# A change to a kernel

A Trainium2 kernel in Tile. Each change is traced through the code before it is run; then its result is given, and at the end why.

## The inputs

From the reference program:

~~~python
D_MODEL = 1024
BATCH = 1
SEQ = 512
DEPTH = 1
N_META = 16
CHUNK = 64
META_PAD = (-N_META) % CHUNK
DN_HEADS = 8
DN_DK = 128
DN_DV = 128
DN_QK = DN_HEADS * DN_DK
DN_VW = DN_HEADS * DN_DV
DN_CONV = 5
SC_WIDTH = 1024
SC_CONV = 3
D_FF = -(-8 * D_MODEL // (3 * 256)) * 256
RMS_EPS = 1e-6
L2_EPS = 1e-6
SPLIT_SIZES = [DN_QK, DN_QK, DN_VW, DN_VW, 2 * DN_HEADS, 2 * DN_HEADS,
               SC_WIDTH, SC_WIDTH, SC_WIDTH, D_MODEL, D_MODEL]
W_IN_COLS = sum(SPLIT_SIZES)
SPLIT_POINTS = list(np.cumsum(SPLIT_SIZES)[:-1].tolist())
DEPTH_2 = 2
EPS_RMS = 1e-6
EPS_LN = 1e-5
W_CONV = D_MODEL
CONV_K = 31
W_POOL = D_MODEL
POOL_WINDOWS = (2, 4, 8, 16)
POOL_GROUPS = len(POOL_WINDOWS)
POOL_GW = W_POOL // POOL_GROUPS
W_EVEN_IN = 3 * W_CONV + 2 * W_POOL
W_EVEN_MIX = W_CONV + W_POOL
LRU_HEADS = 12
LRU_HD = 128
W_LRU = LRU_HEADS * LRU_HD
LRU_CONV_K = 4
LRU_C = 8.0
N_EVEN = (DEPTH_2 + 1) // 2
N_ODD = DEPTH_2 // 2
_drawn_inputs = setup_inputs
def setup_inputs(seed=0):
    out = dict(first_inputs(seed))
    for name, value in second_inputs(seed + 1).items():
        if name != "x":
            out[name + "_2"] = value
    return out
def setup_inputs(seed=0):
    import zlib
    import numpy as np
    out = dict(_drawn_inputs(seed))
    spreads = {}
    factors = {'dn_norm_w': 7.421,
     'norm2_w': 3.879,
     'norm_even_2': 4.611,
     'conv_a_b_2': 8.0,
     'ln_a_g_2': 8.0,
     'ln_a_b_2': 33.067,
     'pool_b_2': 8.0,
     'norm_odd_2': 6.127,
     'b_rg_2': 64.0,
     'b_ig_2': 47.006,
     'final_norm_2': 7.984,
     'conv_c_b_2': 8.0}
    for name, (base, spread) in spreads.items():
        noise = np.random.default_rng([zlib.crc32(name.encode()), seed]).standard_normal(out[name].shape)
        drawn = base * np.exp(spread * noise) if base else spread * noise
        out[name] = __import__('jax').numpy.asarray(drawn.astype(out[name].dtype))
    for name, factor in factors.items():
        out[name] = (out[name] * factor).astype(out[name].dtype)
    return out
~~~

## The kernel

This version passes the check below. Parts that the changes do not touch are left out, as marked.

~~~python
from contextlib import ExitStack
import concourse.bass as bass
import concourse.tile as tile
from concourse import mybir
from concourse._compat import with_exitstack
F32 = mybir.dt.float32
F32R = mybir.dt.float32r
AF = mybir.ActivationFunctionType
ALU = mybir.AluOpType
ADD, SUB, MUL, MIN, MAX = ALU.add, ALU.subtract, ALU.mult, ALU.min, ALU.max
NT = 512
NM = 16
T = NT + NM
D = 1024
KD = 8
DFF = 2816
NFF = DFF // 128
NH = 8
LRU = 12
BIG = 1.0e30
NEG = -1.0e4
WIN = {"q": 0, "k": 8, "v": 16, "z": 24, "sb": 32, "sc": 40, "sx": 48, "ga": 56, "gb": 64, "ba": 72}
PCOLS = {}
# ... lines 24 to 32 left out
NPAR = _off
CCOLS = {}
_off = 0
for _n, _w in [("id", 128), ("tu", 128), ("tl", 128), ("one", 128), ("mf", 128), ("mb", 128),
               ("mm", 32), ("hm", 2), ("sel", 16), ("qs", 2), ("pfix", 4 * 16), ("zz", 1)]:
    CCOLS[_n] = _off
    _off += _w
NCON = _off
NSLOT = 67
PW = dict(norm=4, bc=6, tr=4, mask=4, lt=6, piv=0.9, asm=8, l32=5, l64=5, ms=4, chunk=9, fin=6)
HIP = 100
LAG = 3
POOL_CONV = (0, 3)
CONV = ((0, (0, 3)), (13, (1, 4, 6)), (24, (2, 5, 7)))
TAP, FILL = 1.5, 207
@with_exitstack
def tile_kernel(ctx, tc, x_in, par_in, con_in, w_in, w_dn, w_sc, w_out, w_gu, w_down,
                w_ine, w_pool, w_ok, w_oa, w_ob, w_ino, w_ri, w_ok2, w_om2, out, dbg=None):
    nc = tc.nc
    V, S, G, PE = nc.vector, nc.scalar, nc.gpsimd, nc.tensor
    dbg = dbg or {}
    cp = ctx.enter_context(tc.tile_pool(name="cp", bufs=1))
    wp = ctx.enter_context(tc.tile_pool(name="wp", bufs=3))
    gp = ctx.enter_context(tc.tile_pool(name="gp", bufs=1))
    dr = ctx.enter_context(tc.tile_pool(name="dr", bufs=1, space=bass.MemoryType.DRAM))
    pm = ctx.enter_context(tc.tile_pool(name="pm", bufs=4, space=bass.MemoryType.PSUM))
    par = cp.tile([128, NPAR], F32, name="par")
    con = cp.tile([128, NCON], F32, name="con")
    nc.scalar.dma_start(par, par_in)
    nc.scalar.dma_start(con, con_in)
    def pcol(n, i=0, w=1):
        o = PCOLS[n] + i
        return par[:, o:o + w]
    def cons(n, w, o=0):
        o += CCOLS[n]
        return con[:, o:o + w]
# ... lines 69 to 72 left out
    eps = cp.tile([128, 4], F32, name="eps")
# ... lines 74 to 77 left out
    def dump(name, ap):
        if name in dbg:
            nc.gpsimd.dma_start(dbg[name], ap)
    def hi():
        return tc.high_priority(offset=HIP)
    def slot(nm, n=NT, dt=F32):
        return gp.tile([128, T], dt, tag="g", name=nm, bufs=NSLOT)[:, :n]
    def slot3(nm, a, b, dt=F32):
        return slot(nm, a * b, dt).rearrange("p (a b) -> p a b", a=a)
    def small(nm, n):
        return gp.tile([128, 256], F32, tag="sm", name=nm, bufs=8)[:, :n]
    def small3(nm, a, b):
        return small(nm, a * b).rearrange("p (a b) -> p a b", a=a)
    def stat(nm, n=NT):
        return gp.tile([128, T], F32, tag="bc", name=nm, bufs=4)[:, :n]
    def pair(nm, n=NT):
        return slot(nm + "h", n, F32R), slot(nm + "l", n, F32R)
    def bank(nm="mm"):
        return pm.tile([128, 512], F32, tag="mm", name=nm, bufs=MMB[0])
    MMB = [4]
    last_w = [None]
    whe = [S]
    def wload(src, n, tags=("wh", "wl"), bufs=2):
        with hi():
            raw = wp.tile([128, 1024], F32, tag="wr", name="wr", bufs=4)
            last_w[0] = nc.sync.dma_start(raw[:, :n], src)
            wh = wp.tile([128, 1024], F32R, tag=tags[0], name="wh", bufs=bufs)
            wl = wp.tile([128, 1024], F32R, tag=tags[1], name="wl", bufs=bufs)
            if whe[0] is S:
                S.copy(wh[:, :n], raw[:, :n])
            else:
                V.tensor_copy(wh[:, :n], raw[:, :n])
            G.tensor_tensor(wl[:, :n], raw[:, :n], wh[:, :n].bitcast(F32), SUB)
        return wh, wl
    def mm3(ps, wt, o, xh, xl, first, last):
        wh, wl = wt
        PE.matmul(ps, wh[:, o:o + 128], xh, start=first, stop=False)
        PE.matmul(ps, wh[:, o:o + 128], xl, start=False, stop=False)
        PE.matmul(ps, wl[:, o:o + 128], xh, start=False, stop=last)
    def split(src, pr, eng=S):
        if eng is S:
            S.copy(pr[0], src)
        else:
            V.tensor_copy(pr[0], src)
        V.tensor_tensor(pr[1], src, pr[0].bitcast(F32), SUB)
    def evac(dst, p, R):
        with hi():
            V.tensor_tensor(dst, p, R, MUL)
    def dense(units, xs):
        ps = bank()
        nk = sum(k for _, k in units)
        i = 0
        for src, k in units:
            wt = wload(src, k * 128)
            for j in range(k):
                xh, xl = xs(i)
                mm3(ps, wt, j * 128, xh, xl, i == 0, i == nk - 1)
                i += 1
        return ps
    hx = [None] * KD
    def hxs(i):
        return hx[i]
    def hxx(i):
        h, l = hx[i]
        return h[:, NM:T], l[:, NM:T]
    def norm_in(k, src, gcol, n, eng=S):
        hx[k] = pair("hx", n)
        if eng is S:
            S.activation(hx[k][0], src, AF.Copy, scale=gcol)
        else:
            V.tensor_scalar(hx[k][0], src, gcol, None, MUL)
        V.scalar_tensor_tensor(hx[k][1], src, gcol, hx[k][0].bitcast(F32), MUL, SUB)
    lc = cp.tile([128, LRU], F32, name="lc")
    lt_ = cp.tile([128, LRU], F32, name="lt_")
# ... lines 152 to 157 left out
    lc2 = cp.tile([128, LRU], F32, name="lc2")
    V.tensor_scalar(lc2, lc, 2.0, None, MUL)
    yb_d = dr.tile([8, 128, NT], F32, name="yb_d")
    gr_d = dr.tile([16, NT], F32, name="gr_d")
    gm_d = dr.tile([8, NM], F32, name="gm_d")
    bm_d = dr.tile([8, NM], F32, name="bm_d")
    c1 = ExitStack()
    pd = c1.enter_context(tc.tile_pool(name="pd", bufs=4, space=bass.MemoryType.PSUM))
    def dbank(nm):
        return pd.tile([128, 512], F32, tag="dn", name=nm)
    R1 = cp.tile([128, T], F32, name="R1")
# ... lines 169 to 175 left out
    for k in range(KD):
# ... lines 177 to 180 left out
        else:
            sq = slot("sq", T)
            S.activation(sq, hr, AF.Square)
            V.tensor_tensor(acc, acc, sq, ADD)
    def proj(blk, pieces, wt=None, mk=None):
        wh, wl = wt or wload(w_in[blk], 1024)
        pss = [(mk or bank)("mm") for _ in pieces]
        for j in range(KD):
            h, l = hx[j]
            o = j * 128
            for p, (a, n) in zip(pss, pieces):
                PE.matmul(p[:, :n], wh[:, o:o + 128], h[:, a:a + n], start=(j == 0), stop=False)
                PE.matmul(p[:, :n], wh[:, o:o + 128], l[:, a:a + n], start=False, stop=False)
            for p, (a, n) in zip(pss, pieces):
                PE.matmul(p[:, :n], wl[:, o:o + 128], h[:, a:a + n], start=False, stop=(j == KD - 1))
        return [(p[:, :n], a, n) for p, (a, n) in zip(pss, pieces)]
    FULL = [(0, 264), (264, 264)]
    TAIL = [(14, 256), (270, 258)]
# ... lines 199 to 216 left out
    nega = cp.tile([128, 1], F32, name="nega")
# ... lines 218 to 231 left out
    beta = cp.tile([128, 4, 16], F32, name="beta")
    V.tensor_copy(beta[:, :, 0:8], gt[:, :, 64:72])
    V.tensor_copy(beta[:, :, 8:16], gt[:, :, 96:104])
    gc = cp.tile([128, 4, 16], F32, name="gc")
    gl = cp.tile([128, 4, 16], F32, name="gl")
# ... lines 237 to 244 left out
    eg = cp.tile([128, 4, 16], F32, name="eg")
    neg_eg = cp.tile([128, 4, 16], F32, name="neg_eg")
    bd = cp.tile([128, 4, 16], F32, name="bd")
# ... lines 248 to 262 left out
    grm = cp.tile([8, NM], F32, name="grm")
# ... lines 264 to 266 left out
    mcol = cp.tile([32, 3, 4], F32, name="mcol")
# ... lines 268 to 273 left out
    mrow = cp.tile([32, 128], F32, name="mrow")
    nc.sync.dma_start(mrow, gm_d.rearrange("(o h) t -> o (h t)", o=1).to_broadcast([32, 128]))
    mbd = cp.tile([32, 4], F32, name="mbd")
    V.tensor_tensor(mbd, mcol[:, 2, :], mcol[:, 0, :], SUB)
    S.activation(mbd, mbd, AF.Exp)
    V.tensor_tensor(mbd, mbd, mcol[:, 1, :], MUL)
    mbh = cp.tile([32, 2, 4], F32, name="mbh")
    for h in range(2):
        V.tensor_scalar(mbh[:, h, :], mbd, con[0:32, CCOLS["hm"] + h:CCOLS["hm"] + h + 1], None, MUL)
    def shifted(y, x, o, n, e, w):
        lo, hi_ = max(0, -(o + e)), min(n, x.shape[1] - o - e)
        V.scalar_tensor_tensor(y[:, lo:hi_], x[:, o + lo + e:o + hi_ + e], w, y[:, lo:hi_], MUL, ADD)
    def conv5(st, kind, j, h):
        cb = slot("cb", T)
        for p, a, n in proj(WIN[kind] + h, TAIL if kind == "q" else FULL):
            evac(cb[:, a:a + n], p, R1[:, a:a + n])
        o, n = (NM, NT) if kind == "q" else (0, T)
        y = slot("y", n)
        cw = {"q": 0, "k": 8, "v": 16}[kind] + h
        S.activation(y, cb[:, o:o + n], AF.Copy, scale=pcol("dnc", cw * 5 + 2))
        for i in (0, 1, 3, 4):
            shifted(y, cb, o, n, i - 2, pcol("dnc", cw * 5 + i))
        th = slot("th", n)
        S.activation(th, y, AF.Tanh, scale=0.5)
        V.scalar_tensor_tensor(y, th, 1.0, y, ADD, MUL)
        st[kind, j] = y
    def heads(hb, st):
        return [(5.4, lambda kind=kind, j=j: conv5(st, kind, j, 2 * hb + j)) for kind in "qkv" for j in range(2)]
    def delta(hb, st, zs):
        steps = []
        def add(w):
            def deco(f):
                steps.append((w, f))
                return f
            return deco
        nd = dr.tile([4, T], F32, name=f"nd{hb}")
        ld = dr.tile([65, 32, 32], F32, name=f"ld{hb}")
        dd = dr.tile([65, 32, 32], F32, name=f"dd{hb}")
        @add(PW["norm"])
        def _():
            pn = dbank("pn")
            pmn = dbank("pmn")
            i = 0
            for kind in "qk":
                for j in range(2):
                    s = st[kind, j]
                    n = NT if kind == "q" else T
                    sq = slot("sqq", n)
                    S.activation(sq, s, AF.Square)
                    sel = cons("sel", 4, 4 * i)
                    PE.matmul(pn[0:4, :], sel, sq[:, n - NT:n], start=(i == 0), stop=(i == 3))
                    if kind == "k":
                        PE.matmul(pmn[0:4, 0:NM], sel, sq[:, 0:NM], start=(j == 0), stop=(j == 1))
                    i += 1
            nr = slot("nr", T)[0:4]
            qs = con[0:4, CCOLS["qs"]:CCOLS["qs"] + 1]
            qb = con[0:4, CCOLS["qs"] + 1:CCOLS["qs"] + 2]
            S.activation(nr[:, NM:T], pn[0:4, :], AF.Sqrt, scale=qs, bias=qb)
            S.activation(nr[:, 0:NM], pmn[0:4, 0:NM], AF.Sqrt, scale=qs, bias=qb)
            V.reciprocal(nr, nr)
            nc.sync.dma_start(nd, nr)
        @add(PW["bc"])
        def _():
            for j in range(2):
                for i, kind in enumerate("qk"):
                    bc = stat("bc", T)
                    r = 2 * i + j
                    nc.sync.dma_start(bc, nd[r:r + 1, :].to_broadcast([128, T]))
                    if kind == "q":
                        V.tensor_tensor(st["q", j], st["q", j], bc[:, NM:T], MUL)
                    else:
                        V.tensor_tensor(st["k", j], st["k", j], bc, MUL)
        @add(PW["tr"])
        def _():
            km = small("km", 64).rearrange("p (a h t) -> p a h t", a=2, h=2)
            for j in range(2):
                G.tensor_copy(km[:, 0, j, :], st["k", j][:, 0:NM])
                G.tensor_copy(km[:, 1, j, :], st["v", j][:, 0:NM])
            st["km"] = km
            for j in range(2):
                for kind in "kv":
                    ps = dbank("trp")
                    for c in range(4):
                        PE.transpose(ps[:, c * 128:(c + 1) * 128],
                                     st[kind, j][:, NM + c * 128:NM + (c + 1) * 128], ident)
                    tk = slot3(kind + "tok", 4, 128)
                    S.copy(tk, ps.rearrange("p (c t) -> p c t", c=4))
                    st[kind + "t", j] = tk
            ps = dbank("trm")
            kmt = small3("kmt", 2, 128)[0:32]
            for i in range(2):
                PE.transpose(ps[0:32, i * 128:(i + 1) * 128], km[:, i].rearrange("p h t -> p (h t)"), ident)
            S.copy(kmt, ps[0:32, 0:256].rearrange("p (c t) -> p c t", c=2))
            st["kmt"] = kmt
        L, A, W = {}, {}, {}
        gbs = {}
        def load_g(j, d):
            gb = stat("gb")
            nc.sync.dma_start(gb, gr_d[8 * d + 2 * hb + j:8 * d + 2 * hb + j + 1, :].to_broadcast([128, NT]))
            gbs[j, d] = gb
        def products(j):
            kT, qT = st["k", j], st["q", j]
            pk = dbank("pk")
            pq = dbank("pq")
            for c in range(4):
                kc = kT[:, NM + c * 128:NM + (c + 1) * 128]
                PE.matmul(pk[:, c * 128:(c + 1) * 128], kc, kc, start=True, stop=True)
            for c in range(4):
                kc = kT[:, NM + c * 128:NM + (c + 1) * 128]
                PE.matmul(pq[:, c * 128:(c + 1) * 128], kc, qT[:, c * 128:(c + 1) * 128], start=True, stop=True)
            st["pk", j], st["pq", j] = pk, pq
        def masked(j, d):
            h = 8 * d + 2 * hb + j
            gb, pk, pq = gbs[j, d], st["pk", j], st["pq", j]
            E = slot3("E", 4, 128)
            for c in range(4):
                V.scalar_tensor_tensor(E[:, c, :], gb[:, c * 128:(c + 1) * 128], gc[:, c, h:h + 1],
                                       cons("mb" if d else "mf", 128), SUB, MIN)
            S.activation(E, E, AF.Exp)
            L[d, j] = slot3("L", 4, 128)
            for c in range(4):
                V.scalar_tensor_tensor(L[d, j][:, c, :], pk[:, c * 128:(c + 1) * 128], beta[:, c, h:h + 1],
                                       E[:, c, :], MUL, MUL)
            V.tensor_tensor(E, pq.rearrange("p (c t) -> p c t", c=4), E, MUL)
            A[d, j] = E
        for j in range(2):
            for d in range(2):
                @add(PW["mask"])
                def _(j=j, d=d):
                    load_g(j, d)
                    if d == 0:
                        products(j)
                    masked(j, d)
        @add(PW["lt"])
        def _():
            km = st["km"][:, 0].rearrange("p h t -> p (h t)")
            ps = dbank("pkm")
            PE.matmul(ps[0:32, 0:32], km, km, start=True, stop=True)
            Em = small("Em", 32)[0:32]
            Lm = small("Lm", 32)[0:32]
            V.scalar_tensor_tensor(Em, mrow[:, 32 * hb:32 * hb + 32], mcol[:, 0, hb:hb + 1],
                                   con[0:32, CCOLS["mm"]:CCOLS["mm"] + 32], SUB, MIN)
            S.activation(Em, Em, AF.Exp)
            V.scalar_tensor_tensor(Lm, ps[0:32, 0:32], mcol[:, 1, hb:hb + 1], Em, MUL, MUL)
            lt = slot3("lt", 16, 32)
            for b in range(4):
                q = slice(32 * b, 32 * b + 32)
                for j in range(2):
                    S.copy(lt[q, 4 * j:4 * j + 4], L[0, j][q, :, q])
                    V.transpose(lt[q, 8 + 4 * j:12 + 4 * j], L[1, j][q, :, q])
                nc.sync.dma_start(ld[16 * b:16 * b + 16].rearrange("n j i -> j n i"), lt[q])
            nc.sync.dma_start(ld[64:65].rearrange("n j i -> j n i"), Lm.rearrange("j (n i) -> j n i", n=1))
            lf = wp.tile([128, 1024], F32, tag="lf", name="lf", bufs=1)[0:65].rearrange("p (i c) -> p i c", i=32)
            nc.sync.dma_start(lf, ld)
            st["lf"] = lf
        def pivot(a):
            if a == 0:
                df = wp.tile([128, 1024], F32, tag="df", name="df", bufs=1)[0:65]
                V.tensor_tensor(df.rearrange("p (i c) -> p i c", i=32), st["lf"], st["lf"], SUB)
                V.memset(df[:, 0:1024:33], 1.0)
                st["df"] = df.rearrange("p (i c) -> p i c", i=32)
            lf, df = st["lf"], st["df"]
            ni = 31 - a
            tv = small3("ltmp", ni, a + 1)[0:65]
            V.tensor_tensor(tv, lf[:, a, a + 1:32].unsqueeze(2).to_broadcast([65, ni, a + 1]),
                            df[:, a:a + 1, 0:a + 1].to_broadcast([65, ni, a + 1]), MUL)
            V.tensor_tensor(df[:, a + 1:32, 0:a + 1], df[:, a + 1:32, 0:a + 1], tv, SUB)
        for a in range(31):
            steps.append((PW["piv"], lambda a=a: pivot(a)))
        @add(PW["asm"])
        def _():
            nc.sync.dma_start(dd, st["df"])
            for k in L:
                W[k] = slot3("W", 4, 128)
                G.tensor_tensor(W[k], L[k], L[k], SUB)
            D64 = slot3("D64", 8, 64)
            G.tensor_tensor(D64.rearrange("p n c -> p (n c)"), L[0, 0].rearrange("p n c -> p (n c)"),
                            L[0, 0].rearrange("p n c -> p (n c)"), SUB)
            X = slot3("X", 16, 32)
            Y = slot3("Y", 16, 32)
            Xm = small3("Xm", 2, 32)[0:32]
            for b in range(4):
                nc.sync.dma_start(X[32 * b:32 * b + 32], dd[16 * b:16 * b + 16].rearrange("n i c -> i n c"))
            nc.sync.dma_start(Xm[:, 0:1, :], dd[64:65].rearrange("n i c -> i n c"))
            V.transpose(Y, X)
            V.transpose(Xm[:, 1, :], Xm[:, 0, :])
            for b in range(4):
                q = slice(32 * b, 32 * b + 32)
                for j in range(2):
                    V.tensor_copy(W[0, j][q, :, q], Y[q, 4 * j:4 * j + 4])
                    V.tensor_copy(W[1, j][q, :, q], X[q, 8 + 4 * j:12 + 4 * j])
            for b, (src, n0) in enumerate(((X, 0), (X, 0), (Y, 8), (Y, 8))):
                q = slice(32 * b, 32 * b + 32)
                o = 32 * (b % 2)
                S.copy(D64[q, :, o:o + 32], src[q, n0:n0 + 8])
            st["X"], st["Y"], st["Xm"], st["D64"] = X, Y, Xm, D64
        def LW(M, d, n):
            return M[d, n // 4][:, n % 4, :]
        @add(PW["l32"])
        def _():
            X, Y, D64 = st["X"], st["Y"], st["D64"]
            pq = dbank("l32q")
            qv = pq[:, 0:256].rearrange("p (n c) -> p n c", n=8)
            pairs = [(0, 1, 0), (0, 3, 2), (1, 0, 1), (1, 2, 3)]
            for d, r, c in pairs:
                src = Y if d else X
                for n in range(8):
                    PE.matmul(qv[32 * r:32 * r + 32, n, :], LW(L, d, n)[32 * c:32 * c + 32, 32 * r:32 * r + 32],
                              src[32 * c:32 * c + 32, 8 * d + n, :], start=True, stop=True)
            Q = small3("Q", 8, 32)
            S.copy(Q, qv)
            pw = dbank("l32w")
            wv = pw[:, 0:256].rearrange("p (n c) -> p n c", n=8)
            dv = pq[:, 256:512].rearrange("p (n c) -> p n c", n=8)
            for d, r, c in pairs:
                src = X if d else Y
                q = slice(32 * r, 32 * r + 32)
                for n in range(8):
                    PE.matmul(wv[32 * c:32 * c + 32, n, :], Q[q, n, :], src[q, 8 * d + n, :], start=True, stop=True)
            for d, r, c in (pairs[0], pairs[3]):
                src = X if d else Y
                q = slice(32 * r, 32 * r + 32)
                for n in range(8):
                    PE.matmul(dv[q, n, :], src[q, 8 * d + n, :], Q[q, n, :], start=True, stop=True)
            for d, r, c in pairs:
                for j in range(2):
                    V.tensor_scalar(W[d, j][32 * c:32 * c + 32, :, 32 * r:32 * r + 32],
                                    wv[32 * c:32 * c + 32, 4 * j:4 * j + 4], -1.0, None, MUL)
            V.tensor_scalar(D64[32:64, :, 0:32], dv[32:64], -1.0, None, MUL)
            V.tensor_scalar(D64[64:96, :, 32:64], dv[64:96], -1.0, None, MUL)
        @add(PW["l64"])
        def _():
            D64 = st["D64"]
            pq = dbank("l64q")
            qv = pq.rearrange("p (n c) -> p n c", n=8)
            for d, r, c in ((0, 64, 0), (1, 0, 64)):
                for n in range(8):
                    PE.matmul(qv[r:r + 64, n, :], LW(L, d, n)[c:c + 64, r:r + 64], D64[c:c + 64, n, :],
                              start=True, stop=True)
            Q6 = slot3("Q6", 8, 64)
            S.copy(Q6, qv)
            pw = dbank("l64w")
            wv = pw.rearrange("p (n c) -> p n c", n=8)
            for d, r, c in ((0, 64, 0), (1, 0, 64)):
                for n in range(8):
                    PE.matmul(wv[c:c + 64, n, :], Q6[r:r + 64, n, :], LW(W, d, n)[r:r + 64, r:r + 64],
                              start=True, stop=True)
            for d, r, c in ((0, 64, 0), (1, 0, 64)):
                for j in range(2):
                    V.tensor_scalar(W[d, j][c:c + 64, :, r:r + 64], wv[c:c + 64, 4 * j:4 * j + 4], -1.0, None, MUL)
        oa = {}
        @add(PW["ms"])
        def _():
            ps = dbank("mt")
            PE.matmul(ps[0:32, 0:128], st["Xm"][:, 1, :], st["kmt"][:, 1, :], start=True, stop=True)
            vm = small3("vm", 2, 128)[0:32]
            for j in range(2):
                S.activation(vm[:, j, :], ps[0:32, 0:128], AF.Copy, scale=mbh[:, j, hb:hb + 1])
            ps = dbank("ms")
            PE.matmul(ps[:, 0:256], st["kmt"][:, 0, :], vm.rearrange("p h e -> p (h e)"), start=True, stop=True)
            ST = slot3("ST", 4, 128)
            S.copy(ST[:, 0:2, :], ps[:, 0:256].rearrange("p (h e) -> p h e", h=2))
            st["ST"] = ST
            for j in range(2):
                oa[j] = slot3("oacc", 4, 128)
        def chunk(step):
            ST = st["ST"]
            ch = [(d, j, step if d == 0 else 3 - step) for d in range(2) for j in range(2)]
            live = [i for i, (d, j, c) in enumerate(ch) if d == 0 or step > 0]
            pk = dbank("pks")
            for i in live:
                d, j, c = ch[i]
                PE.matmul(pk[:, i * 128:(i + 1) * 128], st["k", j][:, NM + c * 128:NM + (c + 1) * 128], ST[:, i, :],
                          start=True, stop=True)
            r = slot3("r", 4, 128)
            for i in live:
                d, j, c = ch[i]
                h = 8 * d + 2 * hb + j
                V.scalar_tensor_tensor(r[:, i, :], pk[:, i * 128:(i + 1) * 128], neg_eg[:, c, h:h + 1],
                                       st["vt", j][:, c, :], MUL, ADD)
            pqs = dbank("pqs")
            for i in live:
                d, j, c = ch[i]
                PE.matmul(pqs[:, i * 128:(i + 1) * 128], st["q", j][:, c * 128:(c + 1) * 128], ST[:, i, :],
                          start=True, stop=True)
            pt = dbank("pt")
            for i, (d, j, c) in enumerate(ch):
                PE.matmul(pt[:, i * 128:(i + 1) * 128], W[d, j][:, c, :],
                          r[:, i, :] if i in live else st["vt", j][:, c, :], start=True, stop=True)
            if step < 3:
                vd = slot3("vd", 4, 128)
                for i, (d, j, c) in enumerate(ch):
                    h = 8 * d + 2 * hb + j
                    S.activation(vd[:, i, :], pt[:, i * 128:(i + 1) * 128], AF.Copy, scale=bd[:, c, h:h + 1])
            vn = slot3("vn", 4, 128)
            for i, (d, j, c) in enumerate(ch):
                h = 8 * d + 2 * hb + j
                S.activation(vn[:, i, :], pt[:, i * 128:(i + 1) * 128], AF.Copy, scale=beta[:, c, h:h + 1])
            if step < 3:
                pS = dbank("pS")
                for i, (d, j, c) in enumerate(ch):
                    PE.matmul(pS[:, i * 128:(i + 1) * 128], st["kt", j][:, c, :], vd[:, i, :], start=True, stop=True)
                SN = slot3("ST", 4, 128)
                for i, (d, j, c) in enumerate(ch):
                    h = 8 * d + 2 * hb + j
                    if i in live:
                        V.scalar_tensor_tensor(SN[:, i, :], ST[:, i, :], gl[:, c, h:h + 1],
                                               pS[:, i * 128:(i + 1) * 128], MUL, ADD)
                    else:
                        S.copy(SN[:, i, :], pS[:, i * 128:(i + 1) * 128])
                st["ST"] = SN
            po = dbank("po")
            for i, (d, j, c) in enumerate(ch):
                PE.matmul(po[:, i * 128:(i + 1) * 128], A[d, j][:, c, :], vn[:, i, :], start=True, stop=True)
            for i, (d, j, c) in enumerate(ch):
                pi = po[:, i * 128:(i + 1) * 128]
                if step < 2:
                    S.copy(oa[j][:, c, :], pi)
                else:
                    V.tensor_tensor(oa[j][:, c, :], oa[j][:, c, :], pi, ADD)
            for i in live:
                d, j, c = ch[i]
                h = 8 * d + 2 * hb + j
                V.scalar_tensor_tensor(oa[j][:, c, :], pqs[:, i * 128:(i + 1) * 128], eg[:, c, h:h + 1],
                                       oa[j][:, c, :], MUL, ADD)
        for step in range(4):
            steps.append((PW["chunk"], lambda step=step: chunk(step)))
        @add(PW["fin"])
        def _():
            ss = small("ss", 8)
            junk = small("junk", 128)
            for j in range(2):
                for c in range(4):
                    S.activation(junk, oa[j][:, c, :], AF.Square, accum_out=ss[:, 4 * j + c:4 * j + c + 1])
            S.activation(ss, ss, AF.Sqrt, scale=1.0 / 128, bias=eps[:, 1:2])
            V.reciprocal(ss, ss)
            for j in range(2):
                for c in range(4):
                    V.tensor_scalar(oa[j][:, c, :], oa[j][:, c, :], ss[:, 4 * j + c:4 * j + c + 1], None, MUL)
                ps = dbank("otp")
                for c in range(4):
                    PE.transpose(ps[:, c * 128:(c + 1) * 128], oa[j][:, c, :], ident)
                z = zs[2 * hb + j]
                V.scalar_tensor_tensor(z, ps, dnw, z, MUL, MUL)
        return steps
    dnw = cp.tile([128, 1], F32, name="dnw")
    V.tensor_scalar(dnw, pcol("dnw"), 0.5, None, MUL)
    zs = [None] * 8
    def zgate(h):
        ps = dense([(w_in[WIN["z"] + h], 8)], hxx)
        z = slot("z")
        evac(z, ps, R1[:, NM:T])
        th = slot("zth")
        S.activation(th, z, AF.Tanh, scale=0.5)
        V.scalar_tensor_tensor(z, th, 1.0, z, ADD, MUL)
        zs[h] = z
    yc = [None] * 8
    def short_conv(m):
# ... lines 632 to 638 left out
        y = slot("scy")
        S.activation(y, c_[:, 2:NT + 2], AF.Copy, scale=pcol("scc", 3 * m + 1))
        for i in (0, 2):
            shifted(y, c_, 2, NT, i - 1, pcol("scc", 3 * m + i))
        ps = dense([(w_in[WIN["sb"] + m], 8)], hxx)
        b_ = slot("scb")
        evac(b_, ps, R1[:, NM:T])
        V.tensor_tensor(y, y, b_, MUL)
        yc[m] = pair("yc")
        split(y, yc[m])
    def tgate(name, m):
        ps = dense([(w_in[WIN[name] + m], 8)], hxx)
        g = slot("t" + name)
        evac(g, ps, R1[:, NM:T])
        S.activation(g, g, AF.Tanh, scale=0.5)
        return g
    def branch_b(m):
        g = tgate("gb", m)
        ps = dense([(w_sc[m], 8)], lambda i: yc[i])
        V.scalar_tensor_tensor(g, g, 1.0, ps, ADD, MUL)
        nc.sync.dma_start(yb_d[m], g)
    tga = [None] * 8
    def branch_a(m):
        tga[m] = tgate("ga", m)
    def run(steps):
        for _, f in steps:
            f()
    def weave(a, b):
        ta, tb = sum(w for w, _ in a), sum(w for w, _ in b)
        ia = ib = 0
        ca = cb = 0.0
        while ia < len(a) or ib < len(b):
            if ib >= len(b) or (ia < len(a) and ca / ta <= cb / tb):
                ca += a[ia][0]
                a[ia][1]()
                ia += 1
            else:
                cb += b[ib][0]
                b[ib][1]()
                ib += 1
    sts = [{} for _ in range(4)]
    def many(w, f, r):
        return [(w, lambda m=m: f(m)) for m in r]
    run(heads(0, sts[0]))
    weave(delta(0, sts[0], zs), many(15.8, short_conv, range(0, 2)) + many(5.2, zgate, (0, 1)) + heads(1, sts[1])
          + many(15.8, short_conv, range(2, 4)))
    weave(delta(1, sts[1], zs), many(15.8, short_conv, range(4, 6)) + many(5.2, zgate, (2, 3)) + heads(2, sts[2])
          + many(15.8, short_conv, range(6, 8)))
    weave(delta(2, sts[2], zs), many(10.4, branch_b, range(0, 2)) + many(5.2, zgate, (4, 5)) + heads(3, sts[3])
          + many(10.4, branch_b, range(2, 4)))
    weave(delta(3, sts[3], zs), many(5.2, zgate, (6, 7)) + many(10.4, branch_b, range(4, 8))
          + many(5.2, branch_a, range(8)))
    c1.close()
    pm2 = ctx.enter_context(tc.tile_pool(name="pm2", bufs=4, space=bass.MemoryType.PSUM))
    nb = [0]
    def bank(nm="mm"):
        nb[0] += 1
        if nb[0] % 2:
            return pm2.tile([128, 512], F32, tag="mm2", name=nm, bufs=4)
        return pm.tile([128, 512], F32, tag="mm", name=nm, bufs=4)
    def dense_all(src_k, src_m, xs, done):
# ... lines 700 to 706 left out
        for m in range(KD):
# ... lines 708 to 711 left out
            done(m, pss[m])
    og = [None] * 8
    for h in range(8):
        og[h] = pair("og")
        split(zs[h], og[h])
        dump(f"og{h}", zs[h])
    mg = [None] * 8
    for m in range(8):
        ps = dense([(w_dn[m], 8)], lambda i: og[i])
        g = tga[m]
        yb = stat("ybr")
# ... lines 723 to 725 left out
        V.tensor_tensor(g, g, yb, ADD)
        mg[m] = pair("mg")
        split(g, mg[m])
        dump(f"mg{m}", g)
    res = [None] * KD
    class Norm:
        def __init__(self, square=True):
            self.acc = None
            self.square = square
        def add(self, src):
            if self.acc is None:
                self.acc = stat("acc")
                if self.square:
                    S.activation(self.acc, src, AF.Square)
                else:
                    V.tensor_copy(self.acc, src)
                return
            if self.square:
                sq = slot("sq")
                S.activation(sq, src, AF.Square)
            else:
                sq = src
            V.tensor_tensor(self.acc, self.acc, sq, ADD)
        def total(self):
            ps = bank("rs")
            PE.matmul(ps, ones, self.acc, start=True, stop=True)
            return ps
        def rstd(self, e=0):
            R = stat("R")
            S.activation(R, self.total(), AF.Sqrt, scale=1.0 / D, bias=eps[:, e:e + 1])
            V.reciprocal(R, R)
            return R
    nm = Norm()
    for m in range(KD):
        ps = dense([(w_out[m], 8)], lambda i: mg[i])
        res[m] = slot("res")
        with tc.issue_after(last_w[0].ins):
            nc.sync.dma_start(res[m], x_in[:, m, NM:T])
        V.scalar_tensor_tensor(res[m], ps, 0.5, res[m], MUL, ADD)
        norm_in(m, res[m], pcol("n2", m), NT, V)
        nm.add(res[m])
        dump(f"h1{m}", res[m])
    R = nm.rstd()
    ff = [None] * NFF
    for f in range(NFF):
        pg = dense([(w_gu[f], 8)], hxs)
        pu = dense([(w_gu[NFF + f], 8)], hxs)
        g = slot("g")
        evac(g, pg, R)
        S.activation(g, g, AF.Silu)
        u = slot("u")
        evac(u, pu, R)
        V.tensor_tensor(u, u, g, MUL)
        ff[f] = pair("ff")
        split(u, ff[f])
    gfe = cp.tile([128, 8], F32, name="gfe")
    V.tensor_tensor(gfe, pcol("nf", 0, 8), pcol("ne", 0, 8), MUL)
    nm = Norm()
    for m in range(KD):
        ps = dense([(w_down[m][:, 0:1024], 8), (w_down[m][:, 1024:2048], 8), (w_down[m][:, 2048:2816], 6)],
                   lambda i: ff[i])
        V.tensor_tensor(res[m], ps, res[m], ADD)
        norm_in(m, res[m], gfe[:, m:m + 1], NT, V)
        nm.add(res[m])
        dump(f"h2{m}", res[m])
    R = nm.rstd()
    nm = Norm()
    for m in range(KD):
        V.scalar_tensor_tensor(res[m], res[m], pcol("nf", m), R, MUL, MUL)
        nm.add(res[m])
    R3 = nm.rstd()
    V.tensor_tensor(R, R, R3, MUL)
    cae = cp.tile([128, 8 * 31], F32, name="cae")
# ... lines 799 to 801 left out
    def glu(m):
        ps = dense([(w_ine[8 + m], 8)], hxs)
        g = slot("glu")
        evac(g, ps, R)
        S.activation(g, g, AF.Tanh, scale=0.5)
        ps = dense([(w_ine[m], 8)], hxs)
        v = slot("val")
        evac(v, ps, R)
        V.scalar_tensor_tensor(v, g, 1.0, v, ADD, MUL)
        ug[m] = v
    def tap(m, i):
# ... lines 813 to 816 left out
        elif m in POOL_CONV:
            p = stat("tp")
            S.activation(p[:, i:], ug[m][:, :NT - i], AF.Copy, scale=w)
            G.tensor_tensor(ua[m][:, i:], ua[m][:, i:], p[:, i:], ADD)
        else:
            shifted(ua[m], ug[m], 0, NT, -i, w)
        if i == 30:
            usum.add(ua[m])
    sa = [None] * 8
    def agate(m):
        ps = dense([(w_ine[16 + m], 8)], hxs)
        sa[m] = slot("sa")
        evac(sa[m], ps, R)
        S.activation(sa[m], sa[m], AF.Silu)
    yb = [None] * 8
    dl = [None] * 8
    wpl = [None]
    def pooled(m):
# ... lines 835 to 840 left out
        for i in range(g + 1):
            s_ = slot("pq")
            e = 1 << i
            V.tensor_copy(s_[:, 0:e], cur[:, 0:e])
            V.tensor_tensor(s_[:, e:], cur[:, e:], cur[:, :NT - e], ADD)
            cur = s_
        d = slot("pd")
        V.scalar_tensor_tensor(d, cur, 1.0 / w, vb, MUL, SUB)
        V.tensor_tensor(d[:, 0:16], cur[:, 0:16], cons("pfix", 16, 16 * g), MUL)
        V.tensor_tensor(d[:, 0:16], d[:, 0:16], vb[:, 0:16], SUB)
        dl[m] = pair("dp")
        split(d, dl[m])
    pbs = cp.tile([128, 8], F32, name="pbs")
    V.tensor_tensor(pbs, pcol("pb", 0, 8), pcol("ps", 0, 8), MUL)
    def poolout(m):
        g = m // 2
        if m % 4 == 0:
            wpl[0] = wload(w_pool[m // 4], 1024, ("lf", "df"), 1)
        ps = dense([(w_ine[32 + m], 8)], hxs)
        pp = bank()
# ... lines 861 to 867 left out
        V.tensor_tensor(y, y, bg, MUL)
        yb[m] = pair("yb")
        split(y, yb[m])
    def out_b(m):
        ps = dense([(w_ob[m], 8)], lambda i: yb[i])
        V.tensor_tensor(res[m], ps, res[m], ADD)
    taps = []
    for start, ms in CONV:
# ... lines 876 to 888 left out
    nm = Norm()
# ... lines 890 to 901 left out
    nm = Norm()
    def out_a(m, ps):
        V.tensor_tensor(res[m], ps, res[m], ADD)
        norm_in(m, res[m], pcol("no", m), NT, V)
        nm.add(res[m])
        dump(f"h3{m}", res[m])
    dense_all(w_ok, w_oa, lambda i: ya[i], out_a)
    R = nm.rstd()
    yo, xc, xp, uu, ww, go = ([None] * LRU for _ in range(6))
    wri = [None]
    def lru_in(n):
        ps = dense([(w_ino[n], 8)], hxs)
        xb = slot("xb")
        evac(xb, ps, R)
        x = slot("xc")
        S.activation(x, xb, AF.Identity, scale=pcol("cc", 4 * n + 3), bias=pcol("ccb", n))
        for i in range(3):
            shifted(x, xb, 0, NT, i - 3, pcol("cc", 4 * n + i))
        xc[n], xp[n] = x, pair("xp")
        split(x, xp[n])
    def lru_gates(n):
        if n % 4 == 0:
            wri[0] = wload(w_ri[:, n * 256:n * 256 + 1024], 1024, ("lf", "df"), 1)
        o = 256 * (n % 4)
        pr, pi = bank(), bank()
        mm3(pr, wri[0], o, xp[n][0], xp[n][1], True, True)
        mm3(pi, wri[0], o + 128, xp[n][0], xp[n][1], True, True)
        uu[n] = slot("u")
        S.activation(uu[n], pr, AF.Sigmoid, bias=pcol("brg", n))
        i_ = slot("ig")
        S.activation(i_, pi, AF.Sigmoid, bias=pcol("big", n))
        V.tensor_tensor(xc[n], i_, xc[n], MUL)
    def lru_scan(ns):
        for n in ns:
            ww[n] = slot("w")
            S.activation(ww[n], uu[n], AF.Exp, scale=lc2[:, n:n + 1])
            S.activation(uu[n], uu[n], AF.Tanh, scale=lc[:, n:n + 1])
        for n in ns:
            S.activation(uu[n], uu[n], AF.Sqrt, scale=-0.25)
        for n in ns:
            V.scalar_tensor_tensor(uu[n], ww[n], 1.0, uu[n], ADD, MUL)
            V.tensor_tensor(xc[n], xc[n], uu[n], MUL)
            V.tensor_tensor_scan(uu[n], ww[n], xc[n], 0.0, MUL, ADD)
    def lru_gate(n):
        ps = dense([(w_ino[LRU + n], 8)], hxs)
        g = go[n] = slot("og")
        evac(g, ps, R)
        th = slot("oth")
        S.activation(th, g, AF.Tanh, scale=0.5)
        V.scalar_tensor_tensor(g, th, 1.0, g, ADD, MUL)
    def lru_out(n):
        V.tensor_tensor(uu[n], uu[n], go[n], MUL)
        yo[n] = pair("yo")
        split(uu[n], yo[n], V)
    for n in range(LRU + LAG):
        if n < LRU:
            lru_in(n)
        else:
            lru_gate(n - LRU)
        if n >= LAG:
# ... lines 962 to 971 left out
    nm = Norm()
    def out_o(m, ps):
        V.tensor_tensor(res[m], ps, res[m], ADD)
        nm.add(res[m])
        dump(f"h4{m}", res[m])
    dense_all(w_ok2, w_om2, lambda i: yo[i], out_o)
    ps = bank("rs")
    R = stat("R")
# ... lines 980 to 984 left out
    for m in range(KD):
        V.scalar_tensor_tensor(res[m], res[m], pcol("nz", m), R, MUL, MUL)
        (nc.sync if m % 2 else nc.scalar).dma_start(out[:, m, :], res[m])
def pack(inputs):
    import numpy as np
    f = {k: np.asarray(v) for k, v in inputs.items()}
    def blocks(w):
        k, n = w.shape
        return np.ascontiguousarray(
            w.reshape(k // 128, 128, n // 128, 128).transpose(2, 1, 0, 3).reshape(n // 128, 128, k))
    def pairs(b):
        n, _, k = b.shape
        return np.ascontiguousarray(b.reshape(n // 2, 2, 128, k).transpose(0, 2, 1, 3).reshape(n // 2, 128, 2 * k))
    def cols(v, *tail):
        v = np.asarray(v)
        return v.reshape(v.shape[0] // 128, 128, -1).transpose(1, 0, 2).reshape(128, -1)
    h = np.concatenate([f["meta_tokens"], f["x"][0]], 0)
    x = np.ascontiguousarray(h.T.reshape(8, 128, T).transpose(1, 0, 2))
    def rows8(a):
        o = np.zeros((128, 1), np.float32)
        o[0:8, 0] = a[0]
        o[32:40, 0] = a[1]
        return o
# ... lines 1008 to 1022 left out
    def put(n, a):
        cv[:a.shape[0], CCOLS[n]:CCOLS[n] + a.shape[1]] = a
# ... lines 1025 to 1070 left out
_ORDER = ["x", "par", "con", "w_in", "w_dn", "w_sc", "w_out", "w_gu", "w_down",
          "w_ine", "w_pool", "w_ok", "w_oa", "w_ob", "w_ino", "w_ri", "w_ok2", "w_om2"]
def kernel(**inputs):
# ... lines 1074 to 1079 left out
    for name in _ORDER:
        a = np.ascontiguousarray(packed[name])
        arrays[f"in_{name}"] = a
        args.append(nc.dram_tensor(f"in_{name}", a.shape, mybir.dt.from_np(a.dtype), kind="ExternalInput").ap())
    args.append(nc.dram_tensor("out_0", (128, KD, NT), F32, kind="ExternalOutput").ap())
# ... lines 1085 to 1090 left out
~~~

## The check

Each version is built for the chip and then run in the instruction-level simulator with its race detector on. The run must end, and the outputs must be finite and agree with the reference within bounds. A version can fail by a data race, a semaphore race, a deadlock, NaN or inf, wrong values, a read of memory that it has not written, or a refusal by the build. The simulator fills memory that was never written with NaN and refuses most reads of bytes that still belong to an earlier tile. Tile gives a tile its slot at its first write; tiles of one tag take their slots in the order in which the code first writes them, while other ready work may be reordered; a deadlock over slots is found when the kernel is built. The race detector takes semaphore waits and drains, with what follows from them, as order. Queue order serves between TensorE's matmuls and transposes, except in the row-tile case below; on another engine it does not order a compute instruction's write after an earlier compute instruction's read, whatever the distance. It also counts as data races, when nothing orders them, two engines on one PSUM bank and 32-partition quadrant, reads included; two matmuls from different row tiles of one tiling mode into one bank and quadrant; and two Pool instructions in which different Q7 cores both read or both write the same 16 partitions, the cores being counted from each operand's start partition. A wait on an engine's compute instruction covers its earlier compute instructions. Most reads of SBUF or PSUM bytes last written under another tensor's name are refused, padding included.

## Change 1, to the kernel above

~~~diff
--- before.py
+++ after.py
@@ -38,7 +38,7 @@
     CCOLS[_n] = _off
     _off += _w
 NCON = _off
-NSLOT = 67
+NSLOT, NDSLOT = 49, 19
 PW = dict(norm=4, bc=6, tr=4, mask=4, lt=6, piv=0.9, asm=8, l32=5, l64=5, ms=4, chunk=9, fin=6)
 HIP = 100
 LAG = 3
@@ -82,16 +82,20 @@
         return tc.high_priority(offset=HIP)
     def slot(nm, n=NT, dt=F32):
         return gp.tile([128, T], dt, tag="g", name=nm, bufs=NSLOT)[:, :n]
-    def slot3(nm, a, b, dt=F32):
-        return slot(nm, a * b, dt).rearrange("p (a b) -> p a b", a=a)
+    def slot3(nm, a, b):
+        return slot(nm, a * b).rearrange("p (a b) -> p a b", a=a)
+    def dslot(nm, n=NT, dt=F32):
+        return gp.tile([128, T], dt, tag="d", name=nm, bufs=NDSLOT)[:, :n]
+    def dslot3(nm, a, b):
+        return dslot(nm, a * b).rearrange("p (a b) -> p a b", a=a)
     def small(nm, n):
         return gp.tile([128, 256], F32, tag="sm", name=nm, bufs=8)[:, :n]
     def small3(nm, a, b):
         return small(nm, a * b).rearrange("p (a b) -> p a b", a=a)
     def stat(nm, n=NT):
         return gp.tile([128, T], F32, tag="bc", name=nm, bufs=4)[:, :n]
-    def pair(nm, n=NT):
-        return slot(nm + "h", n, F32R), slot(nm + "l", n, F32R)
+    def pair(nm, n=NT, mk=slot):
+        return mk(nm + "h", n, F32R), mk(nm + "l", n, F32R)
     def bank(nm="mm"):
         return pm.tile([128, 512], F32, tag="mm", name=nm, bufs=MMB[0])
     MMB = [4]
@@ -318,14 +322,14 @@
                 for j in range(2):
                     s = st[kind, j]
                     n = NT if kind == "q" else T
-                    sq = slot("sqq", n)
+                    sq = dslot("sqq", n)
                     S.activation(sq, s, AF.Square)
                     sel = cons("sel", 4, 4 * i)
                     PE.matmul(pn[0:4, :], sel, sq[:, n - NT:n], start=(i == 0), stop=(i == 3))
                     if kind == "k":
                         PE.matmul(pmn[0:4, 0:NM], sel, sq[:, 0:NM], start=(j == 0), stop=(j == 1))
                     i += 1
-            nr = slot("nr", T)[0:4]
+            nr = dslot("nr", T)[0:4]
             qs = con[0:4, CCOLS["qs"]:CCOLS["qs"] + 1]
             qb = con[0:4, CCOLS["qs"] + 1:CCOLS["qs"] + 2]
             S.activation(nr[:, NM:T], pn[0:4, :], AF.Sqrt, scale=qs, bias=qb)
@@ -356,7 +360,7 @@
                     for c in range(4):
                         PE.transpose(ps[:, c * 128:(c + 1) * 128],
                                      st[kind, j][:, NM + c * 128:NM + (c + 1) * 128], ident)
-                    tk = slot3(kind + "tok", 4, 128)
+                    tk = dslot3(kind + "tok", 4, 128)
                     S.copy(tk, ps.rearrange("p (c t) -> p c t", c=4))
                     st[kind + "t", j] = tk
             ps = dbank("trm")
@@ -385,12 +389,12 @@
         def masked(j, d):
             h = 8 * d + 2 * hb + j
             gb, pk, pq = gbs[j, d], st["pk", j], st["pq", j]
-            E = slot3("E", 4, 128)
+            E = dslot3("E", 4, 128)
             for c in range(4):
                 V.scalar_tensor_tensor(E[:, c, :], gb[:, c * 128:(c + 1) * 128], gc[:, c, h:h + 1],
                                        cons("mb" if d else "mf", 128), SUB, MIN)
             S.activation(E, E, AF.Exp)
-            L[d, j] = slot3("L", 4, 128)
+            L[d, j] = dslot3("L", 4, 128)
             for c in range(4):
                 V.scalar_tensor_tensor(L[d, j][:, c, :], pk[:, c * 128:(c + 1) * 128], beta[:, c, h:h + 1],
                                        E[:, c, :], MUL, MUL)
@@ -415,7 +419,7 @@
                                    con[0:32, CCOLS["mm"]:CCOLS["mm"] + 32], SUB, MIN)
             S.activation(Em, Em, AF.Exp)
             V.scalar_tensor_tensor(Lm, ps[0:32, 0:32], mcol[:, 1, hb:hb + 1], Em, MUL, MUL)
-            lt = slot3("lt", 16, 32)
+            lt = dslot3("lt", 16, 32)
             for b in range(4):
                 q = slice(32 * b, 32 * b + 32)
                 for j in range(2):
@@ -443,14 +447,12 @@
         @add(PW["asm"])
         def _():
             nc.sync.dma_start(dd, st["df"])
-            for k in L:
-                W[k] = slot3("W", 4, 128)
-                G.tensor_tensor(W[k], L[k], L[k], SUB)
-            D64 = slot3("D64", 8, 64)
+            W.update(L)
+            D64 = dslot3("D64", 8, 64)
             G.tensor_tensor(D64.rearrange("p n c -> p (n c)"), L[0, 0].rearrange("p n c -> p (n c)"),
                             L[0, 0].rearrange("p n c -> p (n c)"), SUB)
-            X = slot3("X", 16, 32)
-            Y = slot3("Y", 16, 32)
+            X = dslot3("X", 16, 32)
+            Y = dslot3("Y", 16, 32)
             Xm = small3("Xm", 2, 32)[0:32]
             for b in range(4):
                 nc.sync.dma_start(X[32 * b:32 * b + 32], dd[16 * b:16 * b + 16].rearrange("n i c -> i n c"))
@@ -510,7 +512,7 @@
                 for n in range(8):
                     PE.matmul(qv[r:r + 64, n, :], LW(L, d, n)[c:c + 64, r:r + 64], D64[c:c + 64, n, :],
                               start=True, stop=True)
-            Q6 = slot3("Q6", 8, 64)
+            Q6 = dslot3("Q6", 8, 64)
             S.copy(Q6, qv)
             pw = dbank("l64w")
             wv = pw.rearrange("p (n c) -> p n c", n=8)
@@ -531,11 +533,11 @@
                 S.activation(vm[:, j, :], ps[0:32, 0:128], AF.Copy, scale=mbh[:, j, hb:hb + 1])
             ps = dbank("ms")
             PE.matmul(ps[:, 0:256], st["kmt"][:, 0, :], vm.rearrange("p h e -> p (h e)"), start=True, stop=True)
-            ST = slot3("ST", 4, 128)
+            ST = dslot3("ST", 4, 128)
             S.copy(ST[:, 0:2, :], ps[:, 0:256].rearrange("p (h e) -> p h e", h=2))
             st["ST"] = ST
             for j in range(2):
-                oa[j] = slot3("oacc", 4, 128)
+                oa[j] = dslot3("oacc", 4, 128)
         def chunk(step):
             ST = st["ST"]
             ch = [(d, j, step if d == 0 else 3 - step) for d in range(2) for j in range(2)]
@@ -545,7 +547,7 @@
                 d, j, c = ch[i]
                 PE.matmul(pk[:, i * 128:(i + 1) * 128], st["k", j][:, NM + c * 128:NM + (c + 1) * 128], ST[:, i, :],
                           start=True, stop=True)
-            r = slot3("r", 4, 128)
+            r = dslot3("r", 4, 128)
             for i in live:
                 d, j, c = ch[i]
                 h = 8 * d + 2 * hb + j
@@ -561,11 +563,11 @@
                 PE.matmul(pt[:, i * 128:(i + 1) * 128], W[d, j][:, c, :],
                           r[:, i, :] if i in live else st["vt", j][:, c, :], start=True, stop=True)
             if step < 3:
-                vd = slot3("vd", 4, 128)
+                vd = dslot3("vd", 4, 128)
                 for i, (d, j, c) in enumerate(ch):
                     h = 8 * d + 2 * hb + j
                     S.activation(vd[:, i, :], pt[:, i * 128:(i + 1) * 128], AF.Copy, scale=bd[:, c, h:h + 1])
-            vn = slot3("vn", 4, 128)
+            vn = dslot3("vn", 4, 128)
             for i, (d, j, c) in enumerate(ch):
                 h = 8 * d + 2 * hb + j
                 S.activation(vn[:, i, :], pt[:, i * 128:(i + 1) * 128], AF.Copy, scale=beta[:, c, h:h + 1])
@@ -573,7 +575,7 @@
                 pS = dbank("pS")
                 for i, (d, j, c) in enumerate(ch):
                     PE.matmul(pS[:, i * 128:(i + 1) * 128], st["kt", j][:, c, :], vd[:, i, :], start=True, stop=True)
-                SN = slot3("ST", 4, 128)
+                SN = dslot3("ST", 4, 128)
                 for i, (d, j, c) in enumerate(ch):
                     h = 8 * d + 2 * hb + j
                     if i in live:
@@ -684,10 +686,9 @@
           + many(15.8, short_conv, range(2, 4)))
     weave(delta(1, sts[1], zs), many(15.8, short_conv, range(4, 6)) + many(5.2, zgate, (2, 3)) + heads(2, sts[2])
           + many(15.8, short_conv, range(6, 8)))
-    weave(delta(2, sts[2], zs), many(10.4, branch_b, range(0, 2)) + many(5.2, zgate, (4, 5)) + heads(3, sts[3])
-          + many(10.4, branch_b, range(2, 4)))
-    weave(delta(3, sts[3], zs), many(5.2, zgate, (6, 7)) + many(10.4, branch_b, range(4, 8))
-          + many(5.2, branch_a, range(8)))
+    weave(delta(2, sts[2], zs), many(10.4, branch_b, range(6)) + many(5.2, zgate, (4, 5))
+          + many(10.4, branch_b, range(6, 8)) + heads(3, sts[3]))
+    weave(delta(3, sts[3], zs), many(5.2, zgate, (6, 7)) + many(5.2, branch_a, range(8)))
     c1.close()
     pm2 = ctx.enter_context(tc.tile_pool(name="pm2", bufs=4, space=bass.MemoryType.PSUM))
     nb = [0]
@@ -758,7 +759,7 @@
     nm = Norm()
     for m in range(KD):
         ps = dense([(w_out[m], 8)], lambda i: mg[i])
-        res[m] = slot("res")
+        res[m] = dslot("res")
         with tc.issue_after(last_w[0].ins):
             nc.sync.dma_start(res[m], x_in[:, m, NM:T])
         V.scalar_tensor_tensor(res[m], ps, 0.5, res[m], MUL, ADD)
@@ -767,6 +768,9 @@
         dump(f"h1{m}", res[m])
     R = nm.rstd()
     ff = [None] * NFF
+    def fpair(f):
+        t = wp.tile([128, 1024], F32R, tag="lf" if f % 2 else "df", name="ff", bufs=1)
+        return t[:, :NT], t[:, NT:]
     for f in range(NFF):
         pg = dense([(w_gu[f], 8)], hxs)
         pu = dense([(w_gu[NFF + f], 8)], hxs)
@@ -776,7 +780,7 @@
         u = slot("u")
         evac(u, pu, R)
         V.tensor_tensor(u, u, g, MUL)
-        ff[f] = pair("ff")
+        ff[f] = pair("ff", NT, dslot) if f % 4 == 1 and f < 20 else fpair(f) if f >= 20 else pair("ff")
         split(u, ff[f])
     gfe = cp.tile([128, 8], F32, name="gfe")
     V.tensor_tensor(gfe, pcol("nf", 0, 8), pcol("ne", 0, 8), MUL)
@@ -825,7 +829,7 @@
     sa = [None] * 8
     def agate(m):
         ps = dense([(w_ine[16 + m], 8)], hxs)
-        sa[m] = slot("sa")
+        sa[m] = dslot("sa")
         evac(sa[m], ps, R)
         S.activation(sa[m], sa[m], AF.Silu)
     yb = [None] * 8
@@ -944,9 +948,9 @@
             V.tensor_tensor_scan(uu[n], ww[n], xc[n], 0.0, MUL, ADD)
     def lru_gate(n):
         ps = dense([(w_ino[LRU + n], 8)], hxs)
-        g = go[n] = slot("og")
+        g = go[n] = dslot("og")
         evac(g, ps, R)
-        th = slot("oth")
+        th = dslot("oth")
         S.activation(th, g, AF.Tanh, scale=0.5)
         V.scalar_tensor_tensor(g, th, 1.0, g, ADD, MUL)
     def lru_out(n):
~~~

### Trace

1. Hunks in order.
- `NSLOT = 67` becomes `NSLOT, NDSLOT = 49, 19`: tags "g" and "d" now hold 68 slots of 528*4 = 2112 B.
- New `dslot` and `dslot3`; `slot3` loses `dt`; `pair` gains `mk=slot`.
- Delta's sqq, nr, tok, E, L, lt, D64, X, Y, Q6, ST, oacc, r, vd and vn move to tag "d".
- In asm, the zeroed W tiles go and `W.update(L)` makes W the same tiles as L.
- The last two weaves put branch_b 0..7 before `heads(3)`.
- `res`, `sa`, `go` and `oth` move to tag "d".
- ff pairs are divided between "g", "d" and the wp tags "lf" and "df".

2. Names. `pair(nm, n=NT, mk=slot)` takes `slot` when it is defined, two functions after `slot`. `mk(nm + "h", n, F32R)` matches both signatures. No printed `slot3` call passes `dt`.

3. Does W over L give wrong values? W used to be zeroed by `G.tensor_tensor(W[k], L[k], L[k], SUB)`; any block of W that is not overwritten now holds L. For d=0, L has partition s and free t.
- Asm writes the four 32x32 diagonal blocks.
- L32 writes blocks (0,1) and (2,3): pairs (0,1,0) and (0,3,2) go to `[32*c.., 32*r..]`.
- L64 writes partitions 0:64, free 64:128.
- The lower blocks are left. There L = pk*beta*E, with E the exponential of min(gb-gc, mask).

The mask contents are left out, but `A[d, j] = E` after `V.tensor_tensor(E, pq..., E, MUL)` goes unchanged into the po matmul. The same E must therefore already vanish on the non-causal side, and with `NEG = -1.0e4` the Exp gives zero. For d=1 the picture is mirrored: X goes on the diagonal, pairs (1,0,1) and (1,2,3) and the block at partitions 64:128, free 0:64 are filled, and the upper side stays zero. Leftover L is zero where W needs zero.

4. Is L destroyed before a read that still needs it?
- Diagonal blocks are read by `S.copy(lt[...], L[0, j][q, :, q])` and its V.transpose partner, before asm.
- L32 reads L at partitions 32c, free 32r. For pair (0,1,0) that is partitions 0:32, free 32:64, exactly the block written at the end of l32. All 32 first-stage matmuls come earlier in the code, and `wv` depends on Q, which depends on them.
- L64 reads `LW(L, d, n)[c:c + 64, r:r + 64]`; for d=0 that is partitions 0:64, free 64:128, which neither asm nor l32 writes. Its W read is the block 64:128 by 64:128, which holds diagonals, (2,3) and a zero (3,2).
- The final write of the l64 block follows `wv`, hence Q6, hence the reads.

Since W[k] and L[k] are one tile, the write-after-read edges are seen in the access history of that tile.

5. D64. It is zeroed from `L[0, 0]` on Pool, while Vector writes `W[0, 0]` diagonals in the same step. The Pool read comes first in the code and shares the tile, so the Vector copy gets a wait. L[0,0] is finite, and subtraction gives 0 whichever block is read.

6. Tag "d" inside one delta. Live through the chunks: 4 tok, 4 E (as A), 4 L (as W) = 12. In asm and l32, D64, X and Y bring 15; at l64, D64 and Q6 make 14. Chunk 0: 12 + ST + r + vd + vn + new ST = 17, then oacc 0 and 1 are first written, 19. Chunk 1: 12 + 2 oacc + ST = 15, then r 16, vd 17, vn 18, new ST 19. Chunk 3 has no vd and no new ST. The peak equals NDSLOT, and r, vd, vn and the old ST are released by matmuls and copies that need no later "d" tile. Between deltas only fin remains, and it reads oacc.

7. Tag "g" during the weaves. Delta no longer takes any "g" tile, so it can always proceed and free its q, k and v.
- Weave 0: hx 16, st0 6, st1 6, yc 8, zs 2 = 38 plus temporaries.
- Weave 1, last short_conv: hx 16, st2 6, yc 16, zs 4 = 42. Seven slots are left once st1 is freed. short_conv is partly left out; y, scb and c_ are the visible temporaries. Freeing st1 needs only chunk 3 and tiles already allocated.
- Weave 2: hx 16, yc 16, st2 6, zs 6 = 44 at zgate 5, plus zth and perhaps a gate. After branch_b 7 the 16 yc slots go, then heads(3) adds 6.
- Weave 3: hx 16, st3 6, zs 8, tga 8 = 38.

8. Does the reorder leave a None? branch_b needs `yc[0..7]`; the last short_conv is in weave 1. fin of delta 2 reads zs[4], zs[5]. Delta weights sum to 127.9 and fin starts at 121.9, ratio 0.953. The other list totals 62.4 + 10.4 + 20.8 + 32.4 = 126, and the zgates end at 72.8. Delta 3: the zgates end at 10.4 of 52. Both are defined before fin.

9. Output and ff phases. mg: 16 og + 16 mg + 8 tga = 40. w_out: 16 mg + 16 hx + sq = 33 in "g", 8 res in "d". For ff, f = 1, 5, 9, 13, 17 take 10 "d" slots: 8 + 10 = 18 of 19. f = 20 takes "df", f = 21 takes "lf". Fifteen pairs take 30 "g" slots; with hx 16, g and u that is 48 of 49. In w_down, ff 30 + new hx 16 + sq = 47, after the last gate/up matmul frees the old hx.

10. fpair bytes. `[128, 1024]` F32R is 4096 B, the slot size of lf and df; halves 0:512 and 512:1024 are both fully written by split before w_down reads them. Delta 3's lf and df readers end long before. The next user, `wload(w_pool[m // 4], 1024, ("lf", "df"), 1)`, comes after w_down. The operands keep dtype and shape.

11. Later "d". sa 8 + res 8 = 16, after the ff tiles are freed. go: res 8 + 12 go + oth = 21 exceeds 19 if all gates are ahead of all outs. Would that lock? `lru_gate` takes no "g" tile; `lru_out(0)` needs go[0], the scanned uu[0] and a "g" pair, none of which waits for a later go. The printed loop places gates 0..2 at n = 12..14; the rest sit in omitted lines.

12. Later "g". LRU at n = 11: hx 16, xc 12, xp 8, uu 9, xb, ig = 47 of 49. The scan's ww could bring 16 + 12 + 12 + 12 = 52, but each ww[n] and xc[n] is released by its own scan, which needs no later tile. The conv stage (hx 16, yb 16, dl, ug, ua) has its schedule left out; its "g" count cannot be formed, only lightened by res and sa.

13. Space. One slot more is 2112 B. The table of widths that gives `NPAR`, the width of par, is left out, so the total cannot be formed.

14. Weighing. The riskiest access is the in-place W; step 3's use of E in A and step 4's block lists close it. Tag "d" peaks exactly at 19 without a cycle. What stays open is slot pressure in the conv stage and the space total, neither shown to fail. The forecast is a pass, with deadlock as the likeliest alternative.

Verdict before the run: it passes the check (chance of passing: 77 in 100).

### Result

The version passed the check.

## Why change 1 passed

A near version deadlocked:

~~~text
DeadlockException: Deadlock detected!
Tile fflf_9296 (needed by I-9298, InstTensorCopy from kernel.py::123) is waiting for a slot of tag 'lf' of pool 'wp' (bufs=1); all of that tag's slots are held by fflf_9224.
Tile wh_9490 (needed by I-9492, InstTensorCopy from kernel.py::111) is waiting for a slot of tag 'wh' (without tag= or offset=, a tile's tag is its name) of pool 'wp' (bufs=2); all of that tag's slots are held by wh_9365, wh_9457.
Tile wr_9611 (needed by I-9612, InstDMACopy from kernel.py::107) is waiting for a slot of tag 'wr' (without tag= or offset=, a tile's tag is its name) of pool 'wp' (bufs=4); all of that tag's slots are held by wr_9488, wr_9518, wr_9548, wr_9581.
[cut]
~~~

From that version to this one:

~~~diff
--- before.py
+++ after.py
@@ -687,8 +687,7 @@
     weave(delta(1, sts[1], zs), many(15.8, short_conv, range(4, 6)) + many(5.2, zgate, (2, 3)) + heads(2, sts[2])
           + many(15.8, short_conv, range(6, 8)))
-    weave(delta(2, sts[2], zs), many(10.4, branch_b, range(0, 2)) + many(5.2, zgate, (4, 5)) + heads(3, sts[3])
-          + many(10.4, branch_b, range(2, 4)))
-    weave(delta(3, sts[3], zs), many(5.2, zgate, (6, 7)) + many(10.4, branch_b, range(4, 8))
-          + many(5.2, branch_a, range(8)))
+    weave(delta(2, sts[2], zs), many(10.4, branch_b, range(6)) + many(5.2, zgate, (4, 5))
+          + many(10.4, branch_b, range(6, 8)) + heads(3, sts[3]))
+    weave(delta(3, sts[3], zs), many(5.2, zgate, (6, 7)) + many(5.2, branch_a, range(8)))
     c1.close()
     pm2 = ctx.enter_context(tc.tile_pool(name="pm2", bufs=4, space=bass.MemoryType.PSUM))
@@ -770,6 +769,7 @@
     R = nm.rstd()
     ff = [None] * NFF
-    def fpair():
-        return [wp.tile([128, 1024], F32R, tag=t, name="ff" + t, bufs=1)[:, :NT] for t in ("lf", "df")]
+    def fpair(f):
+        t = wp.tile([128, 1024], F32R, tag="lf" if f % 2 else "df", name="ff", bufs=1)
+        return t[:, :NT], t[:, NT:]
     for f in range(NFF):
         pg = dense([(w_gu[f], 8)], hxs)
@@ -781,5 +781,5 @@
         evac(u, pu, R)
         V.tensor_tensor(u, u, g, MUL)
-        ff[f] = pair("ff", NT, dslot) if f % 4 == 1 and f < 20 else fpair() if f in (20, 21) else pair("ff")
+        ff[f] = pair("ff", NT, dslot) if f % 4 == 1 and f < 20 else fpair(f) if f >= 20 else pair("ff")
         split(u, ff[f])
     gfe = cp.tile([128, 8], F32, name="gfe")
~~~

The tightest place is the second home of the ff pairs. Each of `lf` and `df` has `bufs=1`, and all 22 pairs stay live until `w_down` reads them. The near version's `fpair()` took one tile from both tags at each call and used only `[:, :NT]`; it was called for f = 20 and again for f = 21. The second call needed `lf` while the first pair held it, and that pair is released only after `w_down`, which needs every ff. The message says this: `fflf_9296` waits for tag `lf`, held by `fflf_9224`. The waits on `wh` and `wr` are likely the weight loads queued behind it.

Here `fpair(f)` takes one 1024-column tile, `"lf" if f % 2 else "df"`, and returns its halves `t[:, :NT], t[:, NT:]`. So f = 20 gets `df`, f = 21 gets `lf`: one request per slot. The other pairs fit: five in tag "d" beside 8 `res` (18 of 19), fifteen in "g".

W over L holds because each L block is read before it is overwritten, by dependencies on one tile. The deciding rule, that a slot with `bufs=1` frees only after its tile's last access, read or write, fits the message and the code. The weave reorder also differs, but the message does not name it.

On a chip. No chip run of this version is shown, and a pass in the simulator leaves that open.

The trace in hindsight. The forecast was right. Steps 9 and 10 decided it: f = 20 takes `df`, f = 21 takes `lf`, one tile each, both halves written.

Step 8's sums hold on a recount: `heads(3)` has six entries of 5.4, so the other list totals 126, and delta's weights are 4+6+4+16+6+27.9+8+5+5+4+36+6 = 127.9.

Step 2 is false in "two functions after `slot`": with the diff applied, `pair` is the seventh function after `slot`. The default still binds, since `slot` is defined first. Step 6 is false where it says that the old ST is released without a later "d" tile: in chunks 0 to 2 the `V.scalar_tensor_tensor` that writes `SN` also reads the old ST, so its release needs SN's slot. That slot is within the count of 19, so the step's conclusion stands.

Step 3 rested on mask constants that are left out, step 11 on the omitted end of the LRU loop, step 12 on the conv schedule, step 13 on the left-out widths that give `NPAR`. The pass settles those doubts for the build and the simulator.

To carry over. When long-lived tiles are moved into tags with `bufs=1`, count the requests for each tag over every call made before the first release, not the tiles of one call.
